# A change to a kernel

A Trainium2 kernel in Tile. Each change is traced through the code before it is run; then its result is given, and at the end why.

## The inputs

From the reference program:

~~~python
D_MODEL = 2048
BATCH = 1
SEQ = 256
DEPTH = 1
DEC_BATCH = 8
DEC_SEQ = 8
PAST_LEN = 2048
PAGE_SIZE = 128
MIX_WIDTH = D_MODEL
M_WIDTH = MIX_WIDTH // 2
M_HEADS = 4
M_DH = M_WIDTH // M_HEADS
G_WIDTH = MIX_WIDTH // 2
G_HEADS = 4
G_DK = G_WIDTH // 2 // G_HEADS
G_DV = G_WIDTH // G_HEADS
G_LOWRANK = 16
GLA_NORMALIZER = 16.0
D_FF = 11 * D_MODEL // 4
CONV_W = 3
CHUNK = 128
EPS = 1e-6
NEG_BIG = -1e30
kernel_name = "hybrid_mlstm_gla_convffn_step"
_drawn_inputs = setup_inputs
def setup_inputs(seed: int = 0) -> dict:
    key = jax.random.key(seed)
    ks = jax.random.split(key, 32)
    n_in = sum(_in_sizes())
    nrm = jax.random.normal
    f32 = jnp.float32
    return {
        "x_prompt": nrm(ks[0], (BATCH, SEQ, D_MODEL), f32),
        "x_sample": nrm(ks[1], (DEC_BATCH, DEC_SEQ, D_MODEL), f32),
        "state_mlstm_C": 0.05 * nrm(ks[2], (DEPTH, DEC_BATCH, M_HEADS, M_DH, M_DH), f32),
        "state_mlstm_n": 0.05 * nrm(ks[3], (DEPTH, DEC_BATCH, M_HEADS, M_DH), f32),
        "state_mlstm_m": nrm(ks[4], (DEPTH, DEC_BATCH, M_HEADS), f32),
        "state_gla_S": 0.05 * nrm(ks[5], (DEPTH, DEC_BATCH, G_HEADS, G_DK, G_DV), f32),
        "state_ffn_conv": nrm(ks[6], (DEPTH, DEC_BATCH, CONV_W - 1, D_FF), f32),
        "w_in": nrm(ks[7], (DEPTH, D_MODEL, n_in), f32) * D_MODEL ** -0.5,
        "mlstm_i_bias": 0.1 * nrm(ks[8], (DEPTH, M_HEADS), f32),
        "mlstm_f_bias": 3.0 + 0.5 * nrm(ks[9], (DEPTH, M_HEADS), f32),
        "gla_alpha_up": nrm(ks[10], (DEPTH, G_LOWRANK, G_HEADS * G_DK), f32) * G_LOWRANK ** -0.5,
        "gla_alpha_bias": 0.01 * nrm(ks[11], (DEPTH, G_HEADS * G_DK), f32),
        "mlstm_head_norm_w": 1.0 + 0.05 * nrm(ks[12], (DEPTH, M_WIDTH), f32),
        "gla_head_norm_w": 1.0 + 0.05 * nrm(ks[13], (DEPTH, G_WIDTH), f32),
        "w_branch_a": nrm(ks[14], (DEPTH, M_WIDTH, D_MODEL), f32) * M_WIDTH ** -0.5,
        "w_branch_b": nrm(ks[15], (DEPTH, G_WIDTH, D_MODEL), f32) * G_WIDTH ** -0.5,
        "w_out": nrm(ks[16], (DEPTH, D_MODEL, D_MODEL), f32) * D_MODEL ** -0.5,
        "norm_mix_w": 1.0 + 0.05 * nrm(ks[17], (DEPTH, D_MODEL), f32),
        "norm_ffn_w": 1.0 + 0.05 * nrm(ks[18], (DEPTH, D_MODEL), f32),
        "ffn_w_up": nrm(ks[19], (DEPTH, D_MODEL, D_FF), f32) * D_MODEL ** -0.5,
        "ffn_w_gate": nrm(ks[20], (DEPTH, D_MODEL, D_FF), f32) * D_MODEL ** -0.5,
        "ffn_conv_w": nrm(ks[21], (DEPTH, CONV_W, D_FF), f32) * CONV_W ** -0.5,
        "ffn_conv_b": 0.01 * nrm(ks[22], (DEPTH, D_FF), f32),
        "ffn_w_down": nrm(ks[23], (DEPTH, D_FF, D_MODEL), f32) * D_FF ** -0.5,
        "final_norm_w": 1.0 + 0.05 * nrm(ks[24], (D_MODEL,), f32),
    }
def setup_inputs(seed=0):
    import zlib
    import numpy as np
    out = dict(_drawn_inputs(seed))
    spreads = {}
    factors = {'gla_alpha_bias': 8.0,
     'mlstm_head_norm_w': 3.758,
     'gla_head_norm_w': 3.235,
     'ffn_conv_b': 8.0}
    for name, (base, spread) in spreads.items():
        noise = np.random.default_rng([zlib.crc32(name.encode()), seed]).standard_normal(out[name].shape)
        drawn = base * np.exp(spread * noise) if base else spread * noise
        out[name] = __import__('jax').numpy.asarray(drawn.astype(out[name].dtype))
    for name, factor in factors.items():
        out[name] = (out[name] * factor).astype(out[name].dtype)
    return out
~~~

## The kernel

This version passes the check below. Parts that the changes do not touch are left out, as marked.

~~~python
from contextlib import ExitStack
import concourse.bass as bass
import concourse.tile as tile
from concourse import mybir
from concourse.masks import make_identity
from concourse._compat import with_exitstack
F32 = mybir.dt.float32
F32R = mybir.dt.float32r
U8 = mybir.dt.uint8
AF = mybir.ActivationFunctionType
ALU = mybir.AluOpType
PSUM = bass.MemoryType.PSUM
P = 128
DM = 2048
NK = DM // P
T = 256
B = 8
S = 8
NS = B * S
N = T + NS
H = 4
DH = 256
DK = 128
DV = 256
DFF = 5632
NF = DFF // P
EPS = 1e-6
RAW = 4
NWARM = 8
BIG = 3.0e38
C_MQ, C_MK, C_MV, C_MO = 0, 1024, 2048, 3072
C_MI, C_MF = 4096, 4100
C_GQ, C_GK, C_GV, C_GR = 4104, 4616, 5128, 6152
C_AL, C_GA, C_GB = 7176, 7192, 9240
TOK = ((0, 128), (128, 128), (256, 64))
@with_exitstack
def step_kernel(ctx: ExitStack, tc: tile.TileContext, a: dict):
    nc = tc.nc
    cp = ctx.enter_context(tc.tile_pool(name="cp", bufs=1))
    tmps = ctx.enter_context(tc.tile_pool(name="tmps", bufs=8))
    ring = ctx.enter_context(tc.tile_pool(name="ring", bufs=3))
    ps = ctx.enter_context(tc.tile_pool(name="ps", bufs=4, space=PSUM))
    def big():
        return ps.tile([P, 512], F32, tag="big", name="big")
    def mx(name="mx"):
        return ps.tile([P, 512], F32, tag="mx", name=name)
    def tmp(name):
        return tmps.tile([P, N], F32, tag="tmp", name=name)
    w_in = a["w_in"][0]
    def weights(src, kc, mc, halves=1, tiles=None):
        raw = ring.tile([P, kc, mc * P], F32, tag="raw", name="raw", bufs=RAW)
        nc.sync.dma_start(raw, src.rearrange("(k p) c -> p k c", p=P))
        hi, lo = tiles or [ring.tile([P, kc, mc * P], F32R, tag=t, name=t, bufs=3) for t in ("wh", "wl")]
        for i in range(halves):
            ks = slice(i * kc // halves, (i + 1) * kc // halves)
            nc.scalar.activation(hi[:, ks], raw[:, ks], AF.Copy)
            nc.vector.tensor_tensor(lo[:, ks], raw[:, ks], hi[:, ks].bitcast(F32), op=ALU.subtract)
        return hi, lo
    def mm3(out, wh, wl, xh, xl, first, last):
        head = nc.tensor.matmul(out, wh, xh, start=first, stop=False)
        nc.tensor.matmul(out, wh, xl, start=False, stop=False)
        nc.tensor.matmul(out, wl, xh, start=False, stop=last)
        return head
    def part_product(out, w, c0, k0, nk, xh, xl, parts=None):
        kc = min(4, nk - k0)
        hi, lo = parts or weights(w[k0 * P:(k0 + kc) * P, c0:c0 + 256], kc, 2)
        for m in range(2):
            for kk in range(kc):
                k = k0 + kk
                head = mm3(out[m][:, :N], hi[:, kk, m * P:(m + 1) * P], lo[:, kk, m * P:(m + 1) * P],
                           xh[k], xl[k], k == 0, k == nk - 1)
        return head
    def product(w, c0, rows, xh, xl, heads=None):
        out = [big(), big()]
        for k0 in range(0, rows // P, 4):
            head = part_product(out, w, c0, k0, rows // P, xh, xl)
            if heads is not None:
                heads.append(head)
        return out
    ident = cp.tile([P, P], F32, name="ident")
    make_identity(nc, ident)
    ones = cp.tile([P, P], F32, name="ones")
    nc.vector.memset(ones, 1.0)
    onesr = cp.tile([P, P], F32R, name="onesr")
    nc.vector.memset(onesr.bitcast(F32), 1.0)
    epsc = cp.tile([P, 1], F32, name="epsc")
    nc.gpsimd.memset(epsc, EPS)
    onec = cp.tile([P, 1], F32, name="onec")
    nc.vector.memset(onec, 1.0)
    mhalf = cp.tile([P, 3], F32, name="mhalf")
    nc.gpsimd.memset(mhalf, -0.5)
    warm = cp.tile([P, 1], F32, name="warm")
    nc.scalar.activation(warm, onec, AF.Copy)
    def warmup(n):
        pw = mx("mx0")
        for _ in range(n):
            nc.tensor.matmul(pw[:, 0:P], ones, ones, start=True, stop=True)
    vecT = cp.tile([P, 52], F32, name="vecT")
    cwT = cp.tile([P, 2, 88], F32, name="cwT")
    rstd_bc = cp.tile([P, N], F32, name="rstd_bc")
    ibias = cp.tile([P, 1], F32, name="ibias")
    dram = ctx.enter_context(tc.tile_pool(name="dram", bufs=1, space=bass.MemoryType.DRAM))
    xT_d = [dram.tile([P, 4, N], F32, name=f"xTd{c}") for c in range(4)]
    def pool(name, bufs, side=None):
        p = tc.tile_pool(name=name, bufs=bufs, side=side, reuse_waits="tile")
        return p, p.__enter__()
    h_pool, hp = pool("hp", 1, "right")
    hH = [hp.tile([P, N], F32R, name=f"hH{k}") for k in range(NK)]
    hL = [hp.tile([P, N], F32R, name=f"hL{k}") for k in range(NK)]
    mg_pool, mg = pool("mg", 1)
    def evac_scaled(dst, pt, scale):
        nc.vector.scalar_tensor_tensor(dst, pt[:, :N], scale, rstd_bc, op0=ALU.mult, op1=ALU.mult)
    with tc.tile_pool(name="st", bufs=1) as st:
        vrow = st.tile([P, 3, P], F32, name="vrow")
        nmr = st.tile([16, P], F32, name="nmr")
        nc.scalar.dma_start(nmr, a["norm_mix_w"].rearrange("o (k p) -> (o k) p", p=P))
        nmw = st.tile([P, 16], F32, name="nmw")
        xn = st.tile([P, 3, DM], F32, name="xn")
        xT = [st.tile([P, 4, N], F32, name=f"xT{c}") for c in range(4)]
        gq_ps = [big(), big()]
        gk_ps = [big(), big()]
        gb5 = mg.tile([P, 5, N], F32, name="gb5")
        alup = mg.tile([P, 512], F32R, name="alup")
        alur = gb5.rearrange("p h n -> p (h n)")[:, 0:512]
        nc.gpsimd.memset(alur, 0.0)
        def x_load(c0, c1):
            nc.sync.dma_start(xn[0:64, 2, c0:c1], a["x_sample"].rearrange("b t c -> (b t) c")[:, c0:c1])
            nc.sync.dma_start(xn[:, 0:2, c0:c1], a["x_prompt"][0].rearrange("(b p) c -> p b c", p=P)[:, :, c0:c1])
        def w_tiles():
            return [ring.tile([P, 4, 256], F32, tag="raw", name="raw", bufs=RAW)] +                    [ring.tile([P, 4, 256], F32R, tag=t, name=t, bufs=3) for t in ("wh", "wl")]
        def w_fetch(w, c0, c, k0=0, k1=4):
            return nc.sync.dma_start(w[0][:, k0:k1], w_in[(4 * c + k0) * P:(4 * c + k1) * P, c0:c0 + 256]
                              .rearrange("(k p) c -> p k c", p=P))
        def w_split(w, ks):
            raw, hi, lo = (t[:, ks] for t in w)
            nc.scalar.activation(hi, raw, AF.Copy)
            nc.vector.tensor_tensor(lo, raw, hi.bitcast(F32), op=ALU.subtract)
        def x_turns(ks):
            pts = [mx("mx2") for _ in ks]
            for js in ((0, 1), (2,)):
                for k, pt in zip(ks, pts):
                    for j in js:
                        nc.tensor.transpose(pt[:, j * P:(j + 1) * P], xn[:, j, k * P:(k + 1) * P], ident)
            return pts
        def x_hi(k, pt):
            nc.scalar.activation(hH[k], pt[:, :N], AF.Copy, scale=nmw[:, k:k + 1])
        def x_lo(k, pt):
            nc.vector.scalar_tensor_tensor(hL[k], pt[:, :N], nmw[:, k:k + 1], hH[k].bitcast(F32),
                                           op0=ALU.mult, op1=ALU.subtract)
        def x_keep(k, pt):
            nc.vector.tensor_copy(xT[k // 4][:, k % 4], pt[:, :N])
        def rows(out, w, k):
            for m in range(2):
                mm3(out[m][:, :N], w[1][:, k % 4, m * P:(m + 1) * P], w[2][:, k % 4, m * P:(m + 1) * P],
                    hH[k], hL[k], k == 0, k == NK - 1)
        with tc.manual_schedule(engines={nc.tensor.engine, nc.scalar.engine, nc.vector.engine, nc.sync.engine}):
            pv = mx("mx1")
            warmup(NWARM - 2)
            nc.tensor.transpose(pv[:, :16], nmr, ident[0:16, 0:16])
            warmup(2)
            for c in range(4):
                nc.vector.memset(xn[64:128, 2, c * 512:(c + 1) * 512], 0.0)
            nc.vector.tensor_copy(nmw, pv[:, :16])
            x_load(0, 256)
            wq, wk_ = w_tiles(), w_tiles()
            w_fetch(wq, C_GQ, 0, 0, 2)
# ... lines 167 to 170 left out
            x_load(512, 1024)
            pts = x_turns((0,)) + x_turns((1,))
            warmup(2)
            for k0 in (0, 2):
                for k in (k0, k0 + 1):
                    x_hi(k, pts[k])
                    x_lo(k, pts[k])
# ... lines 178 to 181 left out
                for k in (k0, k0 + 1):
                    x_keep(k, pts[k])
# ... lines 184 to 187 left out
            sums = st.tile([P, 3, 3], F32, name="sums")
            nc.vector.memset(sums, DM / 3.0)
            junk = st.tile([P, DM // 2], F32, name="junk")
            def x_squares(c):
                c0, c1 = ((0, 512), (512, 1536), (1536, 2048))[c]
                for j, (t0, tn) in enumerate(TOK):
                    nc.scalar.activation(junk[:tn, 0:c1 - c0], xn[:tn, j, c0:c1], AF.Square,
                                         accum_out=sums[:tn, j, c:c + 1])
            for c in range(4):
# ... lines 197 to 200 left out
                if c < 2:
                    x_load(512 * c + 1024, 512 * c + 1536)
                if c == 2:
                    for r in (16, 48, 80, 112):
                        nc.sync.dma_start(alur[r:r + 16], a["gla_alpha_up"][0])
                pts = []
                for k in range(4):
                    if c == 0 and k < 2:
                        continue
                    if c:
                        rows(gk_ps, wk_, 4 * c + k)
                    n = k - 2 if c == 0 else k
                    if c < 3 and n < 2:
                        pts += x_turns((4 * c + 4 + 2 * n, 4 * c + 5 + 2 * n))
                        for i in (2 * n, 2 * n + 1):
                            x_hi(4 * c + 4 + i, pts[i])
                            x_lo(4 * c + 4 + i, pts[i])
                        if c == 0:
                            w_split(nq, slice(2 * n, 2 * n + 2))
                        elif n == 0:
                            w_split(nq, slice(0, 4))
                            if c == 2:
                                x_squares(2)
                                rs = mg.tile([P, 5], F32, name="rs")
                                nc.vector.tensor_reduce(rs[:, 0:3], sums, axis=mybir.AxisListType.X, op=ALU.add)
                                nc.vector.tensor_scalar(rs[:, 0:3], rs[:, 0:3], 1.0 / DM, EPS, op0=ALU.mult, op1=ALU.add)
                                with tc.high_priority():
                                    nc.gpsimd.tensor_tensor(rs[:, 0:3], rs[:, 0:3], mhalf, op=ALU.pow)
                    if c == 0:
                        rows(gk_ps, wk_, k)
                    if c == 3 and k == 1:
# ... lines 232 to 235 left out
                if c < 3:
                    w_split(nk, slice(0, 4))
                    if c < 2:
                        x_squares(c)
                    else:
                        lh = [st.tile([P, P], F32, name=f"lh{j}") for j in range(3)]
                        for j in range(3):
                            spread = nc.vector.tensor_scalar(lh[j], ones, rs[:, j:j + 1], None, op0=ALU.mult)
                    for k in range(4):
                        x_keep(4 * c + 4 + k, pts[k])
                    for k in range(4):
                        rows(gq_ps, nq, 4 * c + 4 + k)
                    wk_ = nk
            gq, gk = (mg.tile([P, 2, N], F32, tag=t, name=t) for t in ("gq", "gk"))
# ... lines 250 to 255 left out
        with tc.issue_after(spread.ins):
            for c in range(4):
                nc.gpsimd.dma_start(xT_d[c], xT[c])
# ... lines 259 to 269 left out
        pv = mx("mx4")
# ... lines 271 to 278 left out
    def cw(j, c):
        return cwT[:, j // 2, (j % 2) * 44 + c:(j % 2) * 44 + c + 1]
    rows_d = dram.tile([4, 456], F32, name="rows")
    v_d = [dram.tile([P, 4, 256], F32, name=f"vd{i}") for i in range(8)]
    rs_d = dram.tile([64, 1], F32, name="rsd")
    hn_d = [dram.tile([P, 4, 160], F32, name=f"hn{i}") for i in range(8)]
    with tc.tile_pool(name="mc", bufs=1, reuse_waits="tile") as mc, \
            tc.tile_pool(name="wk", bufs=2, reuse_waits="tile") as wk:
        def w320(name):
            return wk.tile([P, N], F32, tag="w320", name=name, bufs=8)
        def srows(t):
            return t.rearrange("p (q y) -> p q y", q=4)[:, :, 0:16].rearrange("p q (g t) -> p g q t", t=S)
        segmask = mg.tile([P, N], F32, name="segmask")
# ... lines 292 to 296 left out
        pmask = mc.tile([P, 448], F32, name="pmask")
        nc.gpsimd.memset(pmask, 0.0)
        for c0 in (0, 256):
# ... lines 300 to 309 left out
        i16 = mc.tile([P, 16], F32, name="i16")
# ... lines 311 to 316 left out
        bm = mc.tile([P, 4], F32, name="bm")
        nc.gpsimd.tensor_tensor(bm, i16[:, 0:4], i16[:, 4:8], op=ALU.add)
        qz = mc.tile([P, 2, 272], F32, name="qz")
# ... lines 320 to 323 left out
        for h in (64, 32, 16, 8, 4, 2, 1):
# ... lines 325 to 331 left out
            m8 = mg.tile([P, 2, 64], U8, name=f"lvl{h}")
# ... lines 333 to 335 left out
        dg8 = mg.tile([P, 2, P], U8, name="dg8")
        nc.gpsimd.tensor_copy(dg8[:, 0], ident)
        nc.gpsimd.tensor_copy(dg8[:, 1], ident)
        galS = mc.tile([P, N], F32R, name="galS")
        mp9 = mc.tile([4, 9], F32, name="mp9")
# ... lines 341 to 345 left out
        graw = ring.tile([P, NK, 24], F32, tag="raw", name="graw", bufs=RAW)
        wv = w_in.rearrange("(k p) c -> p k c", p=P)
        nc.gpsimd.dma_start(graw[:, :, 0:8], wv[:, :, C_MI:C_MI + 8])
        nc.gpsimd.dma_start(graw[:, :, 8:24], wv[:, :, C_AL:C_AL + 16])
        pg = big()
        for k0 in range(0, NK, 8):
            raw = graw[:, k0:k0 + 8]
            wg = ring.tile([P, 8, P], F32R, tag="wh", name="wh", bufs=3)
# ... lines 354 to 362 left out
        galT = mg.tile([P, N], F32, name="galT")
# ... lines 364 to 367 left out
        fi = wk.tile([P, 456], F32, tag="bc", name="fi", bufs=2)[:, 0:N]
# ... lines 369 to 384 left out
        gw = mc.tile([96, N], F32, name="gw")
        me = mc.tile([4, 9], F32, name="me")
        cols = mc.tile([P, 3, 96], F32, name="cols")
        n0T = mc.tile([P, 2, 32], F32, name="n0T")
        def decays():
            nc.scalar.activation(gb5, gb5, AF.Exp)
            nc.scalar.activation(gb5, gb5, AF.Ln, bias=onec)
            scanned(0)
        def scanned(h):
            nc.vector.scalar_tensor_tensor(gx[h], gx[h], 0.0, gb[h], op0=ALU.min, op1=ALU.subtract)
            nc.vector.tensor_tensor_scan(gb[h], segmask, gx[h], initial=0.0, op0=ALU.mult, op1=ALU.add)
        def head_gates():
# ... lines 397 to 408 left out
            R1 = wk.tile([P, 512], F32, tag="AT", name="R1")[0:4, 0:456]
# ... lines 410 to 448 left out
        nT = mc.tile([P, 2, 36], F32, name="nT")
        asp = mc.tile([P, 2, P], F32R, name="asp")
        nc.gpsimd.memset(asp.bitcast(F32), 0.0)
        vH, vL, vs = (mc.tile([P, 2, 264], F32R, name=t)[:, :, 0:258] for t in ("vH", "vL", "vs"))
        for t, one in ((vH, 1.0), (vL, 0.0), (vs[0:64], 1.0), (vs[64:128], 0.0)):
            nc.gpsimd.memset(t[:, :, 256:258].bitcast(F32), one)
        def proj2(tag, c0, scale, heads=None):
            t = mg.tile([P, 2, N], F32, tag=tag, name=tag, bufs=1)
            for m, pt in enumerate(product(w_in, c0, DM, hH, hL, heads)):
                evac_scaled(t[:, m], pt, scale)
            return t
        def proj1(dst, c0, scale):
            pt = big()
            for k0 in (0, 8):
                hi, lo = weights(w_in[k0 * P:(k0 + 8) * P, c0:c0 + P], 8, 1)
                for kk in range(8):
                    k = k0 + kk
                    mm3(pt[:, :N], hi[:, kk], lo[:, kk], hH[k], hL[k], k == 0, k == NK - 1)
            evac_scaled(dst, pt, scale)
        def quads(name):
            t = w320(name)[:, 0:256]
            return t, t.rearrange("p (g r x) -> p g r x", g=2, r=4)
        def tok4(t):
            return t.rearrange("p (g x) -> p g x", g=2).unsqueeze(2).broadcast_to([P, 2, 4, 32])
        def turn(pairs):
            (dst, src), *rest = pairs
            first = nc.tensor.transpose(dst, src, ident)
            with tc.issue_after(first.ins):
                for dst, src in rest:
                    nc.tensor.transpose(dst, src, ident)
        def natural_pairs(pa, src):
            return [(pa[:, j * 256 + m * P:j * 256 + (m + 1) * P], src[:, m, j * P:(j + 1) * P])
                    for m in (1, 0) for j in range(2)]
        def natural(src):
            pa = mx("mx7")
            turn(natural_pairs(pa, src))
            return pa
        def turned(i, c0, heads=None):
            vt = wk.tile([P, 640], F32, tag="v", name="vt", bufs=1)
            vp = vt[:, 0:512].rearrange("p (b j m f) -> p m j b f", b=4, j=2, m=2)
            vq = vt[:, 512:640].rearrange("p (g m f) -> p m g f", g=2, m=2)
            for m, pt in enumerate(product(w_in, c0, DM, hH, hL, heads)):
                nc.vector.transpose(vp[:, m], pt[:, 0:T].rearrange("p (j b f) -> p j b f", j=2, b=4))
                nc.vector.transpose(vq[:, m], pt[:, T:N].rearrange("p (g f) -> p g f", g=2))
            nc.gpsimd.dma_start(v_d[i][:, :, 0:128], vt[:, 0:512].rearrange("p (b c) -> p b c", b=4))
            nc.gpsimd.dma_start(v_d[i][:, :, 128:256], vt[:, 512:640].unsqueeze(1).broadcast_to([P, 4, 128]))
        def fetched(i, behind):
            vn = tmps.tile([P, 4, 256], F32, tag="hn", name="vn", bufs=1)
            with tc.issue_after(behind.ins):
                for b in range(4):
                    nc.sync.dma_start(vn[32 * b:32 * b + 32], v_d[i][:, b].rearrange("(i t) c -> t i c", t=32))
            return vn
# ... lines 501 to 517 left out
        def sample_values(pi, A, w):
            for g in range(2):
                Ag = A[32 * g:32 * g + 32, 32 * g:32 * g + 32].rearrange("p (q t) -> p q t", t=S)
                def quad(r):
                    return asp[32 * r:32 * r + 32, g].rearrange("p (q y) -> p q y", q=4)[:, :, 8 * g:8 * g + 8]
                for r in (g, g + 2):
                    nc.scalar.activation(quad(r), Ag, AF.Copy)
                for r in (1 - g, 3 - g):
                    nc.vector.tensor_tensor(quad(r), Ag, quad(g).bitcast(F32), op=ALU.subtract)
            for g in range(2):
                nc.tensor.matmul(pi[:, 0:w], asp[:, g], vs[:, g, 0:w], start=False, stop=(g == 1))
        def numerators(name, A, vn, w):
            vH, vL = vn
            AH = wk.tile([P, 384], F32R, tag="AH", name="AH", bufs=1)
            AL = wk.tile([P, 384], F32R, tag="AL", name="AL", bufs=1)
            nc.scalar.activation(AH, A[:, 0:384], AF.Copy)
            nc.vector.tensor_tensor(AL, A[:, 0:384], AH.bitcast(F32), op=ALU.subtract)
            for blocks in (((0, 0),), ((0, P), (1, T))):
                po = mx(name)
                terms = [(x[:, c:c + P], v[:, j, 0:w]) for j, c in blocks for x, v in ((AH, vH), (AH, vL), (AL, vH))]
                for i, (x, v) in enumerate(terms):
                    nc.tensor.matmul(po[:, 0:w], x, v, start=(i == 0), stop=(i == len(terms) - 1))
                yield po
        def normed(po, head, floor=None):
            sc = wk.tile([P, 3, 4], F32, tag="sc", name="sc")
# ... lines 543 to 556 left out
            hs = wk.tile([P, 768], F32, tag="hs", name="hs", bufs=1)
# ... lines 558 to 569 left out
        def outer(out, kn, vn, w):
            for j in range(2):
                for i, (k_, v_) in enumerate(((kn[0], vn[0]), (kn[0], vn[1]), (kn[1], vn[0]))):
                    nc.tensor.matmul(out, k_[:, j], v_[:, j, 0:w], start=(i == 0 and j == 0), stop=(i == 2 and j == 1))
        def stacked(src, w):
            ks = wk.tile([P, 512], F32R, tag="ks", name="ks", bufs=1)
            nc.scalar.activation(ks[:, 0:w], src, AF.Copy)
            for r in (32, 96):
                nc.vector.tensor_tensor(ks[r:r + 32, 0:w], src[r:r + 32], ks[r:r + 32, 0:w].bitcast(F32), op=ALU.subtract)
            return ks[:, 0:w].bitcast(F32)
        def inter(qs, state, w):
            nd = qs.shape[1]
            for d in range(nd):
                nc.vector.tensor_copy(qzv[:, d, :, :, 0:S], qs[:, d].rearrange("p (g q t) -> p g q t", g=2, q=4))
            pi = mx("mxi")
            for g in range(2):
                for d in range(nd):
                    for r in range(4):
                        c0 = (4 * g + r) * 32
                        nc.tensor.matmul(pi[32 * r:32 * r + 32, 0:w], qz[:, d, c0:c0 + 32], state(4 * g + r, d),
                                         start=(g == 0 and d == 0), stop=False)
            return pi
        def gla_head(h, q, k, v, heads):
            def held(i):
                return tc.issue_after(heads[i].ins) if h == 0 else ExitStack()
            st0 = wk.tile([P, B, DV + 4], F32, tag="state", name="S0", bufs=3)[:, :, 0:DV]
# ... lines 596 to 600 left out
            AT = wk.tile([P, 512], F32, tag="AT", name="AT")
# ... lines 602 to 604 left out
            pr = wk.tile([P, 2, N], F32R, tag="kH", name="pr", bufs=1).rearrange("p d n -> p (d n)")[:, 0:480].bitcast(F32)
# ... lines 606 to 612 left out
            prH, prL = (wk.tile([P, 2, N], F32R, tag=t, name="pr" + t, bufs=1).rearrange("p d n -> p (d n)")[:, 0:480]
# ... lines 614 to 633 left out
                    def view(t):
                        return t[:, :w].rearrange("p (b x t) -> p b x t", x=2, t=hh)
# ... lines 636 to 673 left out
            qe = wk.tile([P, 1, 64], F32, tag="qe", name="qe", bufs=1)
# ... lines 675 to 689 left out
            ebe = wk.tile([P, B], F32, tag="ebe", name="ebe")
# ... lines 691 to 693 left out
            kH, kL = (wk.tile([P, 2, 256], F32R, tag=t, name=t, bufs=1)[:, :, 0:P] for t in ("knH", "knL"))
# ... lines 695 to 700 left out
            sp = wk.tile([P, 512], F32, tag="AT", name="sp")
            nc.scalar.copy(sp[:, 0:256], pS[:, 0:256])
            nc.gpsimd.dma_start(a["o_S_p"][0, 0, h], sp[:, 0:256])
            for b0 in range(0, B, 4):
                km = wk.tile([P, 512], F32R, tag="km", name="km")
# ... lines 706 to 719 left out
        def mlstm_head(h, q, k, v, behind, heads):
            c0t = []
            for half in range(2):
                t = wk.tile([P, 4, 2, DH + 4], F32, tag="state", name="C0", bufs=3)
# ... lines 724 to 730 left out
            kH, kL = (wk.tile([P, 2, 256], F32R, tag=t, name=t, bufs=1) for t in ("knH", "knL"))
# ... lines 732 to 735 left out
            qp, kp = ([wk.tile([P, 2, N], F32R, tag=t + i, name=t + i, bufs=1) for i in "HL"] for t in ("q", "k"))
# ... lines 737 to 742 left out
            bc = wk.tile([P, 456], F32, tag="bc", name="bc", bufs=2)
            nc.gpsimd.dma_start(bc, rows_d[h:h + 1].broadcast_to([P, 456]))
            D = wk.tile([P, 512], F32, tag="AT", name="D")
# ... lines 746 to 753 left out
            qi = wk.tile([P, 2, 64], F32, tag="qi", name="qi", bufs=1)
            nc.vector.tensor_tensor(qi, q[:, :, T:], bc[:, N:N + 64].unsqueeze(1).broadcast_to([P, 2, 64]), op=ALU.mult)
            dec = wk.tile([P, B], F32, tag="dec", name="dec")
# ... lines 757 to 765 left out
            for d in range(2):
# ... lines 767 to 770 left out
                ksum = wk.tile([P, B], F32, tag="ksum", name="ksum")
# ... lines 772 to 791 left out
            co = wk.tile([P, 512], F32, tag="AT", name="co")
# ... lines 793 to 799 left out
            for b0 in range(0, B, 2):
                km = wk.tile([P, 512], F32R, tag="km", name="km")
# ... lines 802 to 815 left out
        for h in range(H):
            if h == 2:
                gq, gk = (mg.tile([P, 2, N], F32, tag=t, name=t) for t in ("gq", "gk"))
# ... lines 819 to 850 left out
    for i, tag in enumerate(("gq", "gk", "q", "k"), 8):
        y2 = mg.tile([P, 2, N], F32R, tag=tag, name=f"y{i}", bufs=1)
        yH[i], yL[i] = y2[:, 0], y2[:, 1]
    for i in (12, 13, 14, 15, 0, 1, 2, 3, 4, 5, 6, 7):
        yH[i] = yp.tile([P, N], F32R, name=f"yH{i}")
        yL[i] = yp.tile([P, N], F32R, name=f"yL{i}")
    def split(dH, dL, src):
        nc.scalar.activation(dH, src, AF.Copy)
        nc.vector.tensor_tensor(dL, src, dH.bitcast(F32), op=ALU.subtract)
    for br, c0 in ((1, C_GR), (0, C_MO)):
        for j in range(4):
            hn = tmps.tile([P, 4, 256], F32, tag="hn", name="hn", bufs=1)[:, :, 0:160]
# ... lines 863 to 878 left out
    mH = [mp.tile([P, N], F32R, name=f"mH{i}") for i in range(16)]
    mL = [mp.tile([P, N], F32R, name=f"mL{i}") for i in range(16)]
    wa, wb, wo = a["w_branch_a"][0], a["w_branch_b"][0], a["w_out"][0]
    for j in range(8):
        acc = []
# ... lines 884 to 900 left out
    x2p = [xp.tile([P, 384], F32, name=f"x2_{k}") for k in range(NK)]
    x2 = [t[:, 0:N] for t in x2p]
    for k in range(NK):
        nc.gpsimd.memset(x2p[k][:, N:384], 0.0)
        nc.gpsimd.dma_start(x2[k], xT_d[k // 4][:, k % 4])
    rstd2 = xp.tile([P, N], F32, name="rstd2")
    sacc = xp.tile([P, N], F32, name="sacc")
    pq = mx("mx25")
    for j in range(8):
        for m, pt in enumerate(product(wo, 256 * j, DM, mH, mL)):
# ... lines 911 to 923 left out
    nc.scalar.activation(rstd2, rstd2, AF.Exp, scale=-0.5)
    m_pool.__exit__(None, None, None)
    f_pool, fp = pool("fp", 1)
    conv0 = fp.tile([P, 704], F32, name="conv0")
    conv1 = fp.tile([P, 18, NF], F32, name="conv1")
    c0src = a["state_ffn_conv"][0].rearrange("b j (c p) -> (b j c) p", p=P)
    with tc.tile_pool(name="c0", bufs=2, side="right", reuse_waits="tile") as c0p:
        for i in range(6):
            r0, rn = i * P, min(P, 704 - i * P)
            cr = c0p.tile([P, P], F32, tag="cr", name="cr")
# ... lines 934 to 941 left out
    yn = yo.tile([P, 3, DM], F32, name="yn")
    wu, wg, wd = a["ffn_w_up"][0], a["ffn_w_gate"][0], a["ffn_w_down"][0]
    LU = T + 2 + B * (S + 2)
    for p0, pn in ((0, 8), (8, 8), (16, 8), (24, 8), (32, 12)):
        last = p0 + pn == NF
        aH, aL = [], []
        for c0 in range(p0, p0 + pn, 2):
            gel = []
            for m, pt in enumerate(product(wu, c0 * P, DM, hH, hL)):
                c = c0 + m
                u = tp.tile([P, LU], F32, tag="u", name="u")
# ... lines 953 to 960 left out
                uc = tp.tile([P, LU], F32, tag="uc", name="uc")
# ... lines 962 to 967 left out
            for m, pt in enumerate(product(wg, c0 * P, DM, hH, hL)):
# ... lines 969 to 974 left out
                xh = ap.tile([P, N], F32R, tag="aH", name="aH")
                xl = ap.tile([P, N], F32R, tag="aL", name="aL")
# ... lines 977 to 979 left out
        if last:
            cv = conv1.rearrange("p r c -> p (r c)")
            for i in range(7):
# ... lines 983 to 985 left out
                ct = tp.tile([P, P], F32, tag="ct", name="ct")
# ... lines 987 to 992 left out
        if last:
            h_pool.__exit__(None, None, None)
            ts_pool, ts = pool("ts", 1, "right")
            fbc = ts.tile([P, DM], F32, name="fbc")
            nc.gpsimd.dma_start(fbc, a["final_norm_w"].rearrange("(o c) -> o c", o=1).broadcast_to([P, DM]))
            ss = ts.tile([P, 3, 4], F32, name="ss")
            rs = ts.tile([P, 3], F32, name="rs")
            tsw = []
        nw = pn - 2 if last else pn
        for j in range(8):
# ... lines 1003 to 1005 left out
            if last and j % 2:
                cb = j // 2
                tsw.append(weights(wd[(NF - 2) * P:NF * P, cb * 512:(cb + 1) * 512], 2, 4,
                                   tiles=[ts.tile([P, 2, 512], F32R, name=f"tw{x}{cb}") for x in "hl"]))
    aS = [ts.tile([P, P], F32R, name=f"aS{i}") for i in range(2)]
# ... lines 1011 to 1014 left out
    ysv = a["o_y_s"].rearrange("b t c -> (b t) c")
    def rows_of(cb, t0):
        b = (mx("mx28") if t0 != 0 else big())
        for kk in range(4):
            nc.tensor.matmul(b[:, kk * P:(kk + 1) * P], x2p[4 * cb + kk][:, t0:t0 + P], ident,
                             is_transpose=True, start=(kk == 0), stop=False)
        return b
    def squares(src, j, cb, tn):
        junk = ts.tile([P, 512], F32, tag="junk", name="junk", bufs=2)
        nc.scalar.activation(junk[:tn], src, AF.Square, accum_out=ss[:tn, j, cb:cb + 1])
    def scale(j, tn):
        r = rs[:tn, j:j + 1]
        nc.vector.tensor_reduce(r, ss[:tn, j, 0:3], axis=mybir.AxisListType.X, op=ALU.add)
        nc.vector.tensor_scalar(r, r, 1.0 / DM, EPS, op0=ALU.mult, op1=ALU.add)
        nc.vector.scalar_tensor_tensor(r, ss[:tn, j, 3:4], 1.0 / DM, r, op0=ALU.mult, op1=ALU.add)
        nc.gpsimd.tensor_tensor(r, r, mhalf[:tn, 0:1], op=ALU.pow)
        return r
    def cols_of(cb):
        return slice(cb * 512, (cb + 1) * 512)
    for cb in range(4):
# ... lines 1035 to 1040 left out
        s1 = ts.tile([64, 512], F32, tag="s1", name="s1", bufs=2)
        nc.scalar.copy(s1, b[64:128])
        xs = yn[0:64, 2, cols_of(cb)]
# ... lines 1044 to 1046 left out
    for cb in range(4):
        xs = yn[0:64, 2, cols_of(cb)]
# ... lines 1049 to 1052 left out
        t0 = j * P
        bs = []
        for cb in range(4):
# ... lines 1056 to 1067 left out
        for cb in ((0, 2, 1, 3) if j else range(4)):
# ... lines 1069 to 1082 left out
TCKW = dict(schedule_with_timeline_sim=True)
_INS = ["x_prompt", "x_sample", "state_mlstm_C", "state_mlstm_n", "state_mlstm_m", "state_gla_S",
# ... lines 1085 to 1088 left out
_OUTS = [("o_y_p", (1, T, DM)), ("o_y_s", (B, S, DM)),
# ... lines 1090 to 1093 left out
def kernel(**inputs):
# ... lines 1095 to 1099 left out
    for name in _INS:
        arrays["in_" + name] = np.ascontiguousarray(inputs[name])
        a[name] = nc.dram_tensor("in_" + name, arrays["in_" + name].shape, F32, kind="ExternalInput").ap()
    for name, shape in _OUTS:
        a[name] = nc.dram_tensor(name, shape, F32, kind="ExternalOutput").ap()
# ... lines 1105 to 1109 left out
~~~

## The check

Each version is built for the chip and then run in the instruction-level simulator with its race detector on. The run must end, and the outputs must be finite and agree with the reference within bounds. A version can fail by a data race, a semaphore race, a deadlock, NaN or inf, wrong values, a read of memory that it has not written, or a refusal by the build. The simulator fills memory that was never written with NaN and refuses most reads of bytes that still belong to an earlier tile. Tile gives a tile its slot at its first write; tiles of one tag take their slots in the order in which the code first writes them, while other ready work may be reordered; a deadlock over slots is found when the kernel is built.

## Change 1, to the kernel above

~~~diff
--- before.py
+++ after.py
@@ -47,9 +47,17 @@
     def tmp(name):
         return tmps.tile([P, N], F32, tag="tmp", name=name)
     w_in = a["w_in"][0]
-    def weights(src, kc, mc, halves=1, tiles=None):
+    def of_rows(w, k0, k1, c0, c1):
+        r = w[k0 * P:k1 * P, c0:c1]
+        if w is w_in and k0 >= 4:
+            c = k0 // 4
+            return w[4 * c * P:4 * (c + 1) * P, c0:c1].rearrange("(p k) c -> p k c", p=P)[:, k0 - 4 * c:k1 - 4 * c]
+        return r.rearrange("(k p) c -> p k c", p=P)
+    def weights(srcs, kc, mc, halves=1, tiles=None):
         raw = ring.tile([P, kc, mc * P], F32, tag="raw", name="raw", bufs=RAW)
-        nc.sync.dma_start(raw, src.rearrange("(k p) c -> p k c", p=P))
+        n = kc // len(srcs)
+        for i, src in enumerate(srcs):
+            nc.sync.dma_start(raw[:, i * n:(i + 1) * n], src)
         hi, lo = tiles or [ring.tile([P, kc, mc * P], F32R, tag=t, name=t, bufs=3) for t in ("wh", "wl")]
         for i in range(halves):
             ks = slice(i * kc // halves, (i + 1) * kc // halves)
@@ -63,7 +71,7 @@
         return head
     def part_product(out, w, c0, k0, nk, xh, xl, parts=None):
         kc = min(4, nk - k0)
-        hi, lo = parts or weights(w[k0 * P:(k0 + kc) * P, c0:c0 + 256], kc, 2)
+        hi, lo = parts or weights([of_rows(w, k0, k0 + kc, c0, c0 + 256)], kc, 2)
         for m in range(2):
             for kk in range(kc):
                 k = k0 + kk
@@ -100,7 +108,7 @@
     rstd_bc = cp.tile([P, N], F32, name="rstd_bc")
     ibias = cp.tile([P, 1], F32, name="ibias")
     dram = ctx.enter_context(tc.tile_pool(name="dram", bufs=1, space=bass.MemoryType.DRAM))
-    xT_d = [dram.tile([P, 4, N], F32, name=f"xTd{c}") for c in range(4)]
+    xT_d = [dram.tile([4 * P, N], F32, name=f"xTd{c}") for c in range(4)]
     def pool(name, bufs, side=None):
         p = tc.tile_pool(name=name, bufs=bufs, side=side, reuse_waits="tile")
         return p, p.__enter__()
@@ -112,10 +120,12 @@
         nc.vector.scalar_tensor_tensor(dst, pt[:, :N], scale, rstd_bc, op0=ALU.mult, op1=ALU.mult)
     with tc.tile_pool(name="st", bufs=1) as st:
         vrow = st.tile([P, 3, P], F32, name="vrow")
-        nmr = st.tile([16, P], F32, name="nmr")
-        nc.scalar.dma_start(nmr, a["norm_mix_w"].rearrange("o (k p) -> (o k) p", p=P))
         nmw = st.tile([P, 16], F32, name="nmw")
-        xn = st.tile([P, 3, DM], F32, name="xn")
+        nc.scalar.dma_start(nmw[:, 0:4], a["norm_mix_w"][0, 0:512].rearrange("(k p) -> p k", p=P))
+        nc.scalar.dma_start(nmw[:, 4:16].rearrange("p (c k) -> p c k", k=4),
+                            a["norm_mix_w"][0, 512:DM].rearrange("(c p k) -> p c k", c=3, p=P))
+        xn = st.tile([P, 3, 512], F32, name="xn")
+        xq = [None] + [st.tile([P, 10, P], F32, name=f"xq{c}") for c in (1, 2, 3)]
         xT = [st.tile([P, 4, N], F32, name=f"xT{c}") for c in range(4)]
         gq_ps = [big(), big()]
         gk_ps = [big(), big()]
@@ -128,9 +138,17 @@
             nc.sync.dma_start(xn[:, 0:2, c0:c1], a["x_prompt"][0].rearrange("(b p) c -> p b c", p=P)[:, :, c0:c1])
         def w_tiles():
             return [ring.tile([P, 4, 256], F32, tag="raw", name="raw", bufs=RAW)] +                    [ring.tile([P, 4, 256], F32R, tag=t, name=t, bufs=3) for t in ("wh", "wl")]
+        def q_load(c):
+            for q in range(4):
+                cs = slice(512 * c + P * q, 512 * c + P * (q + 1))
+                nc.sync.dma_start(xq[c][32 * q:32 * q + 32, 0:8],
+                                  a["x_prompt"][0].rearrange("(b j) c -> j b c", j=32)[:, :, cs])
+        def q_sample(eng, c):
+            xs = a["x_sample"].rearrange("b t c -> (b t) c").rearrange("(g j) c -> j g c", j=32)
+            for q in range(4):
+                eng.dma_start(xq[c][32 * q:32 * q + 32, 8:10], xs[:, :, 512 * c + P * q:512 * c + P * (q + 1)])
         def w_fetch(w, c0, c, k0=0, k1=4):
-            return nc.sync.dma_start(w[0][:, k0:k1], w_in[(4 * c + k0) * P:(4 * c + k1) * P, c0:c0 + 256]
-                              .rearrange("(k p) c -> p k c", p=P))
+            return nc.sync.dma_start(w[0][:, k0:k1], of_rows(w_in, 4 * c + k0, 4 * c + k1, c0, c0 + 256))
         def w_split(w, ks):
             raw, hi, lo = (t[:, ks] for t in w)
             nc.scalar.activation(hi, raw, AF.Copy)
@@ -142,25 +160,22 @@
                     for j in js:
                         nc.tensor.transpose(pt[:, j * P:(j + 1) * P], xn[:, j, k * P:(k + 1) * P], ident)
             return pts
-        def x_hi(k, pt):
-            nc.scalar.activation(hH[k], pt[:, :N], AF.Copy, scale=nmw[:, k:k + 1])
-        def x_lo(k, pt):
-            nc.vector.scalar_tensor_tensor(hL[k], pt[:, :N], nmw[:, k:k + 1], hH[k].bitcast(F32),
+        def x_turn(k):
+            nc.vector.transpose(xT[k // 4][:, k % 4].rearrange("p (b j) -> p b j", j=32),
+                                xq[k // 4].rearrange("p b (i k) -> p k b i", k=4)[:, k % 4])
+        def x_hi(k, x):
+            nc.scalar.activation(hH[k], x, AF.Copy, scale=nmw[:, k:k + 1])
+        def x_lo(k, x):
+            nc.vector.scalar_tensor_tensor(hL[k], x, nmw[:, k:k + 1], hH[k].bitcast(F32),
                                            op0=ALU.mult, op1=ALU.subtract)
-        def x_keep(k, pt):
-            nc.vector.tensor_copy(xT[k // 4][:, k % 4], pt[:, :N])
         def rows(out, w, k):
             for m in range(2):
                 mm3(out[m][:, :N], w[1][:, k % 4, m * P:(m + 1) * P], w[2][:, k % 4, m * P:(m + 1) * P],
                     hH[k], hL[k], k == 0, k == NK - 1)
         with tc.manual_schedule(engines={nc.tensor.engine, nc.scalar.engine, nc.vector.engine, nc.sync.engine}):
-            pv = mx("mx1")
-            warmup(NWARM - 2)
-            nc.tensor.transpose(pv[:, :16], nmr, ident[0:16, 0:16])
-            warmup(2)
-            for c in range(4):
-                nc.vector.memset(xn[64:128, 2, c * 512:(c + 1) * 512], 0.0)
-            nc.vector.tensor_copy(nmw, pv[:, :16])
+            warmup(NWARM)
+            nc.vector.memset(xn[64:128, 2], 0.0)
+            q_sample(nc.scalar, 1)
             x_load(0, 256)
             wq, wk_ = w_tiles(), w_tiles()
             w_fetch(wq, C_GQ, 0, 0, 2)
@@ -168,83 +183,84 @@
             x_load(256, 512)
             w_fetch(wq, C_GQ, 0, 2, 4)
             w_fetch(wk_, C_GK, 0, 2, 4)
-            x_load(512, 1024)
+            q_load(1)
             pts = x_turns((0,)) + x_turns((1,))
             warmup(2)
             for k0 in (0, 2):
                 for k in (k0, k0 + 1):
-                    x_hi(k, pts[k])
-                    x_lo(k, pts[k])
+                    x_hi(k, pts[k][:, :N])
+                    x_lo(k, pts[k][:, :N])
                     w_split(wq, slice(k, k + 1))
                     rows(gq_ps, wq, k)
                 for k in (k0, k0 + 1):
                     w_split(wk_, slice(k, k + 1))
                 for k in (k0, k0 + 1):
-                    x_keep(k, pts[k])
+                    nc.vector.tensor_copy(xT[0][:, k], pts[k][:, :N])
                 if k0 == 0:
                     rows(gk_ps, wk_, 0)
                     pts += x_turns((2,)) + x_turns((3,))
                     rows(gk_ps, wk_, 1)
-            sums = st.tile([P, 3, 3], F32, name="sums")
+            sums = st.tile([P, 3], F32, name="sums")
             nc.vector.memset(sums, DM / 3.0)
-            junk = st.tile([P, DM // 2], F32, name="junk")
-            def x_squares(c):
-                c0, c1 = ((0, 512), (512, 1536), (1536, 2048))[c]
-                for j, (t0, tn) in enumerate(TOK):
-                    nc.scalar.activation(junk[:tn, 0:c1 - c0], xn[:tn, j, c0:c1], AF.Square,
-                                         accum_out=sums[:tn, j, c:c + 1])
+            junk = st.tile([P, 512], F32, name="junk")
+            sq = st.tile([P, 4, N], F32, name="sq")
+            acc = st.tile([P, 4, N], F32, name="acc")
+            rs = mg.tile([P, 5], F32, name="rs")
+            nc.vector.memset(rs[:, 0:3], 1.0)
             for c in range(4):
                 if c < 3:
                     nq, nk = w_tiles(), w_tiles()
                     w_fetch(nq, C_GQ, c + 1)
                     last_fetch = w_fetch(nk, C_GK, c + 1)
-                if c < 2:
-                    x_load(512 * c + 1024, 512 * c + 1536)
-                if c == 2:
-                    for r in (16, 48, 80, 112):
-                        nc.sync.dma_start(alur[r:r + 16], a["gla_alpha_up"][0])
-                pts = []
+                    if c < 2:
+                        q_load(c + 2)
+                    else:
+                        for r in (16, 48, 80, 112):
+                            nc.sync.dma_start(alur[r:r + 16], a["gla_alpha_up"][0])
+                    ks = range(4 * c + 4, 4 * c + 8)
+                    xs = [xT[c + 1][:, k % 4] for k in ks]
+                    for i, k in enumerate(ks):
+                        x_turn(k)
+                        x_hi(k, xs[i])
+                        if i:
+                            x_lo(k - 1, xs[i - 1])
+                    x_lo(k, xs[3])
+                    w_split(nq, slice(0, 4))
+                    if c == 0:
+                        for j, (t0, tn) in enumerate(TOK):
+                            nc.scalar.activation(junk[:tn], xn[:tn, j], AF.Square, accum_out=sums[:tn, j:j + 1])
+                        nc.vector.tensor_scalar(sums, sums, 1.0 / DM, EPS, op0=ALU.mult, op1=ALU.add)
+                    nc.scalar.activation(sq, xT[c + 1], AF.Square)
+                    part = acc[:, 0:2] if c == 0 else acc[:, 2:4]
+                    nc.gpsimd.tensor_tensor(part, sq[:, 0:2], sq[:, 2:4], op=ALU.add)
+                    if c == 1:
+                        nc.gpsimd.tensor_tensor(acc[:, 0:2], acc[:, 0:2], part, op=ALU.add)
                 for k in range(4):
-                    if c == 0 and k < 2:
-                        continue
-                    if c:
+                    if c or k >= 2:
                         rows(gk_ps, wk_, 4 * c + k)
-                    n = k - 2 if c == 0 else k
-                    if c < 3 and n < 2:
-                        pts += x_turns((4 * c + 4 + 2 * n, 4 * c + 5 + 2 * n))
-                        for i in (2 * n, 2 * n + 1):
-                            x_hi(4 * c + 4 + i, pts[i])
-                            x_lo(4 * c + 4 + i, pts[i])
-                        if c == 0:
-                            w_split(nq, slice(2 * n, 2 * n + 2))
-                        elif n == 0:
-                            w_split(nq, slice(0, 4))
-                            if c == 2:
-                                x_squares(2)
-                                rs = mg.tile([P, 5], F32, name="rs")
-                                nc.vector.tensor_reduce(rs[:, 0:3], sums, axis=mybir.AxisListType.X, op=ALU.add)
-                                nc.vector.tensor_scalar(rs[:, 0:3], rs[:, 0:3], 1.0 / DM, EPS, op0=ALU.mult, op1=ALU.add)
-                                with tc.high_priority():
-                                    nc.gpsimd.tensor_tensor(rs[:, 0:3], rs[:, 0:3], mhalf, op=ALU.pow)
-                    if c == 0:
-                        rows(gk_ps, wk_, k)
-                    if c == 3 and k == 1:
+                    if c == 3 and k == 2:
                         pr = mx("mx3")
                         for j, (t0, tn) in enumerate(TOK):
                             nc.tensor.matmul(pr[:, t0:t0 + tn], lh[j][:tn], ident[:tn, :tn], start=True, stop=True)
                         nc.vector.tensor_copy(rstd_bc, pr[:, :N])
                 if c < 3:
-                    w_split(nk, slice(0, 4))
-                    if c < 2:
-                        x_squares(c)
-                    else:
-                        lh = [st.tile([P, P], F32, name=f"lh{j}") for j in range(3)]
-                        for j in range(3):
-                            spread = nc.vector.tensor_scalar(lh[j], ones, rs[:, j:j + 1], None, op0=ALU.mult)
-                    for k in range(4):
-                        x_keep(4 * c + 4 + k, pts[k])
                     for k in range(4):
                         rows(gq_ps, nq, 4 * c + 4 + k)
+                        if c == 2 and k == 2:
+                            pv = mx("mx1")
+                            for j, (t0, tn) in enumerate(TOK):
+                                for i in range(4):
+                                    nc.tensor.matmul(pv[:tn, j:j + 1], acc[:, i, t0:t0 + tn], ones[:, 0:1],
+                                                     start=(i == 0), stop=(i == 3))
+                            for t0, tn, js in ((0, P, slice(0, 2)), (T, 64, slice(2, 3))):
+                                nc.vector.scalar_tensor_tensor(rs[:tn, js], pv[:tn, js], 1.0 / DM, sums[:tn, js],
+                                                               op0=ALU.mult, op1=ALU.add)
+                            with tc.high_priority():
+                                nc.gpsimd.tensor_tensor(rs[:, 0:3], rs[:, 0:3], mhalf, op=ALU.pow)
+                            lh = [st.tile([P, P], F32, name=f"lh{j}") for j in range(3)]
+                            for j in range(3):
+                                spread = nc.vector.tensor_scalar(lh[j], ones, rs[:, j:j + 1], None, op0=ALU.mult)
+                    w_split(nk, slice(0, 4))
                     wk_ = nk
             gq, gk = (mg.tile([P, 2, N], F32, tag=t, name=t) for t in ("gq", "gk"))
             for m in range(2):
@@ -253,9 +269,11 @@
                 evac_scaled(gk[:, m], gk_ps[m], 1.0)
             nc.scalar.activation(alup, alur, AF.Copy)
             nc.vector.tensor_tensor(alup[96:128], alur[96:128], alup[96:128].bitcast(F32), op=ALU.subtract)
+        for c in (2, 3):
+            q_sample(nc.gpsimd, c)
         with tc.issue_after(spread.ins):
             for c in range(4):
-                nc.gpsimd.dma_start(xT_d[c], xT[c])
+                nc.gpsimd.dma_start(xT_d[c].rearrange("(p k) n -> p k n" if c else "(k p) n -> p k n", p=P), xT[c])
         with tc.issue_after(last_fetch.ins):
             nc.sync.dma_start(ibias[0:4], a["mlstm_i_bias"].rearrange("o h -> h o"))
             nc.sync.dma_start(ibias[32:36], a["mlstm_f_bias"].rearrange("o h -> h o"))
@@ -344,9 +362,9 @@
         for r in range(4):
             nc.gpsimd.dma_start(rs[32 * r:32 * r + 32, 3:5], rs_d.rearrange("(g x) o -> x (g o)", g=2))
         graw = ring.tile([P, NK, 24], F32, tag="raw", name="graw", bufs=RAW)
-        wv = w_in.rearrange("(k p) c -> p k c", p=P)
-        nc.gpsimd.dma_start(graw[:, :, 0:8], wv[:, :, C_MI:C_MI + 8])
-        nc.gpsimd.dma_start(graw[:, :, 8:24], wv[:, :, C_AL:C_AL + 16])
+        for k in range(0, NK, 4):
+            nc.gpsimd.dma_start(graw[:, k:k + 4, 0:8], of_rows(w_in, k, k + 4, C_MI, C_MI + 8))
+            nc.gpsimd.dma_start(graw[:, k:k + 4, 8:24], of_rows(w_in, k, k + 4, C_AL, C_AL + 16))
         pg = big()
         for k0 in range(0, NK, 8):
             raw = graw[:, k0:k0 + 8]
@@ -460,7 +478,7 @@
         def proj1(dst, c0, scale):
             pt = big()
             for k0 in (0, 8):
-                hi, lo = weights(w_in[k0 * P:(k0 + 8) * P, c0:c0 + P], 8, 1)
+                hi, lo = weights([of_rows(w_in, k, k + 4, c0, c0 + P) for k in (k0, k0 + 4)], 8, 1)
                 for kk in range(8):
                     k = k0 + kk
                     mm3(pt[:, :N], hi[:, kk], lo[:, kk], hH[k], hL[k], k == 0, k == NK - 1)
@@ -902,7 +920,7 @@
     x2 = [t[:, 0:N] for t in x2p]
     for k in range(NK):
         nc.gpsimd.memset(x2p[k][:, N:384], 0.0)
-        nc.gpsimd.dma_start(x2[k], xT_d[k // 4][:, k % 4])
+        nc.gpsimd.dma_start(x2[k], xT_d[k // 4][(k % 4) * P:(k % 4 + 1) * P])
     rstd2 = xp.tile([P, N], F32, name="rstd2")
     sacc = xp.tile([P, N], F32, name="sacc")
     pq = mx("mx25")
@@ -1005,7 +1023,7 @@
                 nc.vector.tensor_tensor(x2[k], pt[:, :N], x2[k], op=ALU.add)
             if last and j % 2:
                 cb = j // 2
-                tsw.append(weights(wd[(NF - 2) * P:NF * P, cb * 512:(cb + 1) * 512], 2, 4,
+                tsw.append(weights([of_rows(wd, NF - 2, NF, cb * 512, (cb + 1) * 512)], 2, 4,
                                    tiles=[ts.tile([P, 2, 512], F32R, name=f"tw{x}{cb}") for x in "hl"]))
     aS = [ts.tile([P, P], F32R, name=f"aS{i}") for i in range(2)]
     aH, aL = aH[nw:], aL[nw:]
~~~

### Trace

1. The hunks, in order:
   - `of_rows` is new. `weights` takes a list of sources and issues one sync DMA per source into slices of `raw`; `part_product` passes one source.
   - `xT_d` becomes [512, 320] in DRAM.
   - `nmr` goes, and `nmw` is filled by two scalar DMAs. `xn` shrinks to 512 columns, and `xq[1..3]`, each [128, 10, 128], are new.
   - `q_load(c)` writes `xq[c][.., 0:8]`, and `q_sample(eng, c)` writes `xq[c][.., 8:10]`. `w_fetch` uses `of_rows`.
   - `x_turn` is a VectorE transpose from `xq` to `xT`. `x_hi` and `x_lo` take an access pattern, and `x_keep` goes.
   - The squares sum moves to `sq`, `acc` and `pv`; `sums` becomes [128, 3]; `rs` is created earlier.
   - The chunk loop is reordered, and `q_sample(nc.gpsimd, c)` for 2 and 3 follows the scheduled block.
   - The `xT_d` stores and loads, the `graw` loads, `proj1` and `tsw` are adapted.

2. Row order of the contraction. For `w is w_in and k0 >= 4`, slice k of chunk c holds at partition p the row 512c + 4p + k. `hH[4c+k]` must hold the same channel at p. `q_load` puts x[32b+j, 512c+128q+col] at partition 32q+j, block b. `x_turn` takes col = 4i+k and exchanges j with i inside 32x32 blocks, giving partition 32q+i, token 32b+j, channel 128q+4i+k = 4(32q+i)+k. First case q=0, i=0, k=0 gives channel 0; middle q=2, i=5, k=1 gives p=69, channel 277 = 4·69+1; last q=3, i=31, k=3 gives p=127, channel 511. The orders agree.

3. `nmw`: columns 0:4 use `(k p)`, matching the unpermuted chunk 0. Columns 4:16 use `(c p k)` with c=3, p=128, k=4, which is 1536 elements, and column 4+4c+k at p is channel 512+512c+4p+k. This matches step 2.

4. Do all `w_in` readers follow the new order? `proj1` with k0=0 passes sources k=0 and k=4, so `n`=4 and slices 0:4 and 4:8 are filled. With k0=8 the sources are k=8 and k=12. `graw` is filled at k=0, 4, 8, 12, and `part_product` always asks for whole chunks there. `w_fetch(…, 0, 2, 4)` has k0=2 and stays in the plain branch. For `wd`, `w is w_in` is false, and 2 row blocks fill `raw` of kc=2. Nothing is mismatched.

5. DRAM copy of x: for c>0 the store places partition p, slice k at row 4p+k, the natural channel, and c=0 uses `(k p)`. The load of rows (k%4)·128 onward therefore gives natural order for all 16 tiles, as `w_out` needs.

6. Sum of squares. c=0 writes `acc[:, 0:2]`. c=1 writes `acc[:, 2:4]` and adds it into 0:2. c=2 overwrites `acc[:, 2:4]`. The four matmuls per j then sum chunks 1+2 and 3. `sums` is preset to DM/3, and chunk 0 is accumulated into [:tn]; the affine adds EPS once. `rs[64:128, 2]` is preset to 1.0 and is skipped by the `tn`=64 write, so `pow` sees a written value. GpSimd touches only SBUF here; `pv` is read by VectorE, with one PSUM input. The groups in `pv` go one after another, each closed before the next starts. A start clears bits, not data, per the Trainium skill's PSUM page, so earlier columns survive.

7. Who writes the sample blocks of `xq` before `x_turn`? `x_turn(k)` reads `xq[k // 4].rearrange("p b (i k) -> p k b i", k=4)[:, k % 4]`, which covers all ten b, 0 to 9. `xT` has 320 columns, so blocks 8 and 9 become tokens 256 to 319.
   - Trip c=0, ks 4..7, reads `xq[1]`. `q_sample(nc.scalar, 1)` stands before, at the head of the scheduled block, and `q_load(1)` before the loop. All ten blocks are written.
   - Trip c=1, ks 8..11, reads `xq[2]`. `q_load(c + 2)` in trip 0 wrote blocks 0:8 only.
   - Trip c=2, ks 12..15, reads `xq[3]`. `q_load(3)` in trip 1 wrote blocks 0:8 only.

8. Could another line supply `xq[2][:, 8:10]`? The only other writer is `for c in (2, 3): q_sample(nc.gpsimd, c)`, written after the `with tc.manual_schedule` block closes, so after every `x_turn`. Does being on gpsimd, outside the manual engine set, let it serve the earlier read? Dependencies are recorded as instructions are traced. At `x_turn(8)` no write to blocks 8:10 exists, so no read-after-write edge can be made. The later DMA instead receives a write-after-read edge on `x_turn(8)` to `x_turn(11)` and is held behind them. No schedule brings the sample data in first.

9. Do omitted lines stand between? The diff shows the context of the first scheduled block apart from two fetches (the unprinted lines around `w_fetch(wq, C_GQ, 0, 0, 2)` predate `xq` and cannot name it), and the loop is printed in full after the change. No `memset` of `xq` appears. The `st` tiles are each single-buffered with their own name, so no earlier `xq` tile could have filled those bytes.

10. Consequence: `x_turn(8)` on VectorE reads 64 fp32 words per k on each of 128 partitions that nothing has written. They are NaN-filled bytes. If the run were let past it, NaN would go through `x_hi` into `hH[8][:, 256:320]`, and through the square into `acc` and `rs` for the samples.

11. Remaining places. `warmup(NWARM)` reads `ones`, which is written. `pts[k][:, :N]` for chunk 0 reads 320 of 384 written PSUM columns, and `xn[64:128, 2]` is zeroed. `xn` reads in the transposes stay below column 512. The removed `nmr` could be used in lines left out near `pv = mx("mx4")`; that cannot be told. Space falls: `xn` loses 18 KiB per partition, and `xq`, `sq` and `acc` add 15, 5 and 5 KiB, with `junk` smaller by 2 KiB, a small net growth of about 5 KiB whose total cannot be formed.

12. Weighing: the mapping, sums and DRAM layout hold. The certain fault is the read of `xq[2][:, 8:10]` before its only writer, met at trip c=1 on every schedule. Its root is a read of never-written memory; the NaN further on is the same fault seen later. The forecast is a failure by an unwritten read, with NaN as the second possibility for how it is reported.

Verdict before the run: it reads memory that it has not written, or goes out of bounds (chance of passing: 4 in 100).

### Result

The version read memory that it had not written, or went out of bounds.

~~~text
RuntimeError: Attempt to read data for sbuf tensor xq2_141 (id: 53) accessed memory that's partially uninitialized
~~~

## Trying a fix

Step 8 found this fault: the message's `xq2` is `xq[2]`, partially uninitialized because blocks 8:10 are still unwritten at `x_turn(8)`. The loop over (2, 3) calling `q_sample(nc.gpsimd, c)` must be traced before the turns; moving it mends `xq[3]` as well.

~~~diff
--- before.py
+++ after.py
@@ -173,4 +173,6 @@
                 mm3(out[m][:, :N], w[1][:, k % 4, m * P:(m + 1) * P], w[2][:, k % 4, m * P:(m + 1) * P],
                     hH[k], hL[k], k == 0, k == NK - 1)
+        for c in (2, 3):
+            q_sample(nc.gpsimd, c)
         with tc.manual_schedule(engines={nc.tensor.engine, nc.scalar.engine, nc.vector.engine, nc.sync.engine}):
             warmup(NWARM)
@@ -270,6 +272,4 @@
             nc.scalar.activation(alup, alur, AF.Copy)
             nc.vector.tensor_tensor(alup[96:128], alur[96:128], alup[96:128].bitcast(F32), op=ALU.subtract)
-        for c in (2, 3):
-            q_sample(nc.gpsimd, c)
         with tc.issue_after(spread.ins):
             for c in range(4):
~~~

With both sample loads traced first, `x_turn(8)` through `x_turn(15)` wait for writes to all ten blocks. The eight GpSimd DMAs depend on no computed tile, so they add no cycle, and no tile grows. A second fault behind the NaN, in the new sums or in lines left out, remains possible, but the printed mapping and `acc` arithmetic agree, so passing is likely. Chance of passing: 88 in 100.

The patched version passed the check.

The pass confirms that the two moved `q_sample` calls supply blocks 8:10 in time, and that no second fault stood behind the first, within the check's bounds; the patched version was not run on a chip. The patch cures the fault and adds no wait between engines beyond the data that each turn needs. It gives up no part of the change: the calls stay on GpSimd, and only their place in the code moves.

## Why change 1 failed

Of the writes to its bytes, a read waits only for those traced before it; a writer traced later is held behind the read. This rests on the order of the lines in the code, as step 8 applies it. Before the change, `x_load` brought the sample rows and the prompt rows together, ahead of the transposes.

A chip would be harmed too: `x_turn(8)` to `x_turn(15)` would put stale bytes into the sample tokens of 1024 channels (not run).

The trace in hindsight. The forecast before the first run was right, by the true cause. Steps 7 and 8 decided it.

Step 9 is false in "apart from two fetches": the hunks leave one line unprinted there, just after `w_fetch(wq, C_GQ, 0, 0, 2)`. Being unchanged from a kernel without `xq`, it cannot write that tile, so the finding stands.

Step 11 is false in "Space falls": its own figures, 15 + 5 + 5 KiB added against 18 + 2 KiB removed, give a growth of about 5 KiB. It left open whether left-out lines use `nmr` and whether the space suffices; the patched version was built and passed, which settles both. That pass also supports the row order, sums and DRAM layout of steps 2 to 6.

To carry over. When a load is split into parts issued from different places, list for each reader the whole range it covers and check that every part's writer is traced before it, trip by trip, because a writer traced later is ordered behind the read.
